# A change to a kernel

A Trainium2 kernel in raw Bass. Each change is traced through the code before it is run; then its result is given, and at the end why.

## The inputs

From the reference program:

~~~python
D_MODEL = 1024
BATCH = 1
SEQ = 1024
DEPTH = 1
DEC_BATCH = 1
DEC_SEQ = 64
PAST_LEN = 128
CHUNK = 64
SB_HEADS = 8
SB_HEAD_DIM = 128
SB_WIDTH = SB_HEADS * SB_HEAD_DIM
Q_BLOCK = 128
HG_HEADS = 8
HG_KEY_DIM = 128
HG_VAL_DIM = 128
HG_KEY_WIDTH = HG_HEADS * HG_KEY_DIM
HG_VAL_WIDTH = HG_HEADS * HG_VAL_DIM
HG_BLOCK = CHUNK // 4
LB_FLOOR = 1e-30
N_EXPERTS = 64
TOP_K = 8
N_GROUPS = 8
TOPK_GROUPS = 4
D_EXPERT = 256
D_SHARED = 256
ROUTE_SCALE = 2.5
EXPERT_BLOCK = 128
NEG_BIG = -1e9
ALPHA = (2 * DEPTH) ** 0.25
BETA = (8 * DEPTH) ** -0.25
LN_EPS = 1e-5
RMS_EPS = 1e-6
IN_SPLITS = (SB_WIDTH, SB_WIDTH, SB_WIDTH, HG_KEY_WIDTH, HG_KEY_WIDTH, HG_VAL_WIDTH, HG_VAL_WIDTH, D_MODEL, D_MODEL)
IN_WIDTH = sum(IN_SPLITS)
kernel_name = "stickbreak_hgrn2_moe_deepnorm_stream"
F32 = jnp.float32
_drawn_inputs = setup_inputs
def setup_inputs(seed: int = 0) -> dict:
    key = jax.random.key(seed)
    ks = jax.random.split(key, 24)
    def nrm(k, shape, scale):
        return jax.random.normal(k, shape, F32) * scale
    col_scale = jnp.asarray(np.concatenate(
        [np.full((s,), BETA if i in (2, 5) else 1.0, np.float32) for i, s in enumerate(IN_SPLITS)]))
    return {
        "x_prompt": nrm(ks[0], (BATCH, SEQ, D_MODEL), 1.0),
        "x_sample": nrm(ks[1], (DEC_BATCH, DEC_SEQ, D_MODEL), 1.0),
        "cache_sb_k": nrm(ks[2], (DEPTH, DEC_BATCH, PAST_LEN, SB_HEADS, SB_HEAD_DIM), 1.0),
        "cache_sb_v": nrm(ks[3], (DEPTH, DEC_BATCH, PAST_LEN, SB_HEADS, SB_HEAD_DIM), BETA),
        "state_hgrn": nrm(ks[4], (DEPTH, DEC_BATCH, HG_HEADS, HG_KEY_DIM, HG_VAL_DIM), 0.5),
        "ln_in_g": 1.0 + nrm(ks[5], (D_MODEL,), 0.02),
        "ln_in_b": nrm(ks[6], (D_MODEL,), 0.02),
        "w_in": nrm(ks[7], (DEPTH, D_MODEL, IN_WIDTH), D_MODEL ** -0.5) * col_scale,
        "w_out": nrm(ks[8], (DEPTH, SB_WIDTH, D_MODEL), SB_WIDTH ** -0.5 * BETA),
        "hg_norm": 1.0 + nrm(ks[9], (DEPTH, HG_VAL_DIM), 0.02),
        "hg_lb_logits": nrm(ks[10], (DEPTH, HG_KEY_WIDTH), 0.1),
        "ln1_g": 1.0 + nrm(ks[11], (DEPTH, D_MODEL), 0.02),
        "ln1_b": nrm(ks[12], (DEPTH, D_MODEL), 0.02),
        "w_router": nrm(ks[13], (DEPTH, D_MODEL, N_EXPERTS), D_MODEL ** -0.5),
        "router_bias": nrm(ks[14], (DEPTH, N_EXPERTS), 0.01),
        "w_exp_gate": nrm(ks[15], (DEPTH, N_EXPERTS, D_MODEL, D_EXPERT), D_MODEL ** -0.5),
        "w_exp_up": nrm(ks[16], (DEPTH, N_EXPERTS, D_MODEL, D_EXPERT), D_MODEL ** -0.5),
        "w_exp_down": nrm(ks[17], (DEPTH, N_EXPERTS, D_EXPERT, D_MODEL), D_EXPERT ** -0.5 * BETA),
        "w_sh_gate": nrm(ks[18], (DEPTH, D_MODEL, D_SHARED), D_MODEL ** -0.5),
        "w_sh_up": nrm(ks[19], (DEPTH, D_MODEL, D_SHARED), D_MODEL ** -0.5),
        "w_sh_down": nrm(ks[20], (DEPTH, D_SHARED, D_MODEL), D_SHARED ** -0.5 * BETA),
        "ln2_g": 1.0 + nrm(ks[21], (DEPTH, D_MODEL), 0.02),
        "ln2_b": nrm(ks[22], (DEPTH, D_MODEL), 0.02),
    }
def setup_inputs(seed=0):
    import zlib
    import numpy as np
    out = dict(_drawn_inputs(seed))
    spreads = {}
    factors = {'cache_sb_k': 3.578, 'state_hgrn': 8.0, 'hg_norm': 3.02, 'ln2_g': 2.749, 'ln2_b': 2.828}
    for name, (base, spread) in spreads.items():
        noise = np.random.default_rng([zlib.crc32(name.encode()), seed]).standard_normal(out[name].shape)
        drawn = base * np.exp(spread * noise) if base else spread * noise
        out[name] = __import__('jax').numpy.asarray(drawn.astype(out[name].dtype))
    for name, factor in factors.items():
        out[name] = (out[name] * factor).astype(out[name].dtype)
    return out
~~~

## The kernel

This version passes the check below. Parts that the changes do not touch are left out, as marked.

~~~python
from contextlib import ExitStack, nullcontext
import concourse.bass as bass
import numpy as np
from concourse import mybir
F32 = mybir.dt.float32
I32 = mybir.dt.int32
U32 = mybir.dt.uint32
F32R = mybir.dt.float32r
ACT = mybir.ActivationFunctionType
ALU = mybir.AluOpType
AX = mybir.AxisListType
P = 128
D = 1024
KT = D // P
SEQ, DEC, PAST = 1024, 64, 128
T = SEQ + DEC
# ... lines 17 to 23 left out
ALPHA = 2.0 ** 0.25
LN_EPS, RMS_EPS = 1e-5, 1e-6
LB_FLOOR = 1e-30
SCALE = P ** -0.5
LN_SHIFT = 50
LN2 = float(np.log(2.0))
CAP = 192
LOW = 64
LATE = 1 << 16
KEYS = 2 * SEQ
NOBODY = 4 * T
STATIC = 2
RANK_CAPS = [(4, 192), (10, 176), (17, 160), (28, 152), (42, 144), (50, 136), (NE, 128)]
QUAD = 32
GROUPS = CAP // QUAD
DEEP = 3
PLACE_CAP = [next(cap for end, cap in RANK_CAPS if r < end) for r in range(NE)]
LEAST = min(PLACE_CAP)
OVB = max(min(n * -(-(T - LEAST) // P), (T * TOPK - n * (LEAST + 1)) // P + n) for n in range(1, NE + 1)
          if n * (LEAST + 1) <= T * TOPK)
# ... lines 44 to 49 stand in the diff
    return P if t < NT - 1 else T - P * (NT - 1)
def absolute(dve, out, x):
    return dve.scalar_tensor_tensor(out=out, in0=x, scalar=-1.0, in1=x, op0=ALU.mult, op1=ALU.max)
class Chain:
    def __init__(self, eng, sem):
        self.eng, self.sem, self.n = eng, sem, 0
    def __call__(self, ins):
        self.n += 1
        ins.then_inc(self.sem, 1)
        self.eng.wait_ge(self.sem, self.n)
class Phase:
    def __init__(self, nc, names, software_dma=()):
        self.nc, self.stack = nc, ExitStack()
        self.sems = [self.stack.enter_context(nc.semaphore(n)) for n in names.split()]
        self.queued = [self.sems[names.split().index(n)] for n in software_dma]
    def __enter__(self):
        self.block_ctx = self.nc.Block()
        return self.block_ctx.__enter__(), self.sems
    def __exit__(self, *a):
        self.block_ctx.__exit__(*a)
# ... lines 70 to 96 left out
def build(nc, a, o):
    ctx = ExitStack()
    with ctx:
        def sb(name, shape, dt=F32):
            return ctx.enter_context(nc.sbuf_tensor(name, shape, dt))
# ... lines 102 to 106 left out
        ps = ctx.enter_context(nc.psum_tensor("ps", [P, 8, 512], F32))
# ... lines 108 to 110 left out
        before = sb("before", [P, P])
# ... lines 112 to 116 left out
        ys_d = dram("ys_d", [T, D])
        dest_d = dram("dest_d", [P, NT, TOPK], U32)
        picks_d = dram("picks_d", [P, NT, TOPK], U32)
        pairs_d = dram("pairs_d", [P, NT * TOPK * 2], U32)
        step_d, limit_d = dram("step_d", [P, NE]), dram("limit_d", [P, NE])
        def first_experts(stack, suffix):
            return [stack.enter_context(nc.sbuf_tensor(n + suffix, shape, dt)) for n, shape, dt in (
                ("wg", [P, 2, KT, FE], F32), ("wu", [P, 2, KT, FE], F32), ("wd", [P, 2, 2, D], F32), ("xg", [P, 2, GROUPS, D // 4], F32),
                ("tab", [P, NE, 2], U32), ("tabw", [P, NE, 2], F32), ("tb", [NE, CAP, 2], U32), ("tbf", [NE, CAP], F32),
                ("twice", [NE, 2, LOW], F32), ("tabq", [P, GROUPS, NE], U32))]
        constants(nc, ident, ones, before)
        with ExitStack() as c2:
            early = first_experts(c2, "_early")
        mix_ctx = ExitStack()
        def msb(name, shape, dt=F32):
            return mix_ctx.enter_context(nc.sbuf_tensor(name, shape, dt))
        xT = [msb(name, [P, KT, T], F32R) for name in ("xTh", "xTl")]
        woh, wol = (x[:, :, 0:D] for x in xT)
        w_raw, w_high = msb("w_mix_raw", [P, 2, KT, P]), msb("w_mix_high", [P, 2, KT, P], F32R)
# ... lines 136 to 142 stand in the diff
        with Phase(nc, " ".join((SHARED_SEMAPHORES, BRIDGE_SEMAPHORES, EXPERT_SEMAPHORES, LAST_SEMAPHORES))) as (block, sems):
            ns, nb, nl = (len(x.split()) for x in (SHARED_SEMAPHORES, BRIDGE_SEMAPHORES, LAST_SEMAPHORES))
            bridge(nc, block, sems[:ns], sems[ns:ns + nb], a, ps, ident, ones, before, st, w_raw, w_high, late, woh, wol, mT_d, xn_d, h2_d, ys_d, tok_d, plan_d,
                   gates_d, only_d, dest_d, picks_d, pairs_d, step_d, limit_d, place, order, early)
            mix_ctx.close()
            c2 = ctx.enter_context(ExitStack())
            first_experts(c2, "_reserved")
            wg, wu, wd, xg, tab, tabw, tabq = early[:6] + early[-1:]
            bufs = [wg, wu, wd, xg] + [c2.enter_context(nc.sbuf_tensor(n, shape, F32)) for n, shape in (
                ("sl", [P, 2 * CAP]), ("yo", [P, 2, 2, D]))]
            last, added = experts(nc, block, sems[:ns], sems[ns + nb:-nl], a, ps, ident, h2_d, ys_d, order, tab, tabw, tabq, bufs, c2)
            last_norm(nc, block, sems[-nl:], a, o, ps, ys_d, added, *last)
        overflow(nc, a, o, ps, ident, h2_d, ys_d, tok_d, plan_d, gates_d, only_d, dest_d, picks_d, pairs_d, step_d, limit_d, bufs, last)
        c2.close()
def constants(nc, ident, ones, before):
    with Phase(nc, "set_up") as (block, (set_up,)):
        @block.gpsimd
        def _(pool):
            pool.memset(ident[:, :], 0.0).then_inc(set_up, 1)
# ... lines 162 to 169 left out
class Weights:
    def __init__(self, nc, name, raw, high):
        self.nc, self.name, self.raw, self.high = nc, name, raw, high
    def __enter__(self):
        self.stack = ExitStack()
        self.low = self.stack.enter_context(self.nc.sbuf_tensor(self.name + "_low", [P, 2, KT, P], F32R))
# ... lines 176 to 179 left out
COLUMNS = {"q": C_SQ, "k": C_SK, "v": C_SV, "hq": C_HQ, "hf": C_HF, "hi": C_HI, "hg": C_HG, "gs": C_GS, "gh": C_GH}
PARTS = [(0, 256), (256, 256), (512, 256), (768, 256), (SEQ, DEC)]
SLOT_LEVELS = [[i for i, hw in enumerate(LEVELS) if 2 * hw <= cw] for _, cw in PARTS]
DIFFS = [2 * len(x) + 1 for x in SLOT_LEVELS]
# ... lines 184 to 193 left out
class MixerSteps:
    def __init__(self):
        self.list, self.groups, self.last, self.at = [], [], [], {}
        first = sum(([("hq", 0, i), ("v", 0, i)] for i in range(3)), [])
        self.pre = self.add(first + self.next_head(0)[6:])
        self.attn, self.pieces, self.hgrn = [], [], []
        for h in range(HEADS):
            f, i, r = (self.three(x, h) for x in ("hf", "hi", "I"))
            n = self.three("N", h - 1) if h else [None] * 3
            q = self.three("hq", h + 1) if h + 1 < HEADS else [None] * 3
# ... lines 204 to 209 left out
            for slot, step in ((8, late[0]),):
                pieces[slot].append((self.at[step], 0, KT // 2))
                whole = pieces[slot + 1].index((self.at[step], 0, KT))
                pieces[slot + 1][whole] = self.at[step], KT // 2, KT
# ... lines 214 to 234 left out
    def next_head(self, h):
        return sum((self.three(k, h) for k in ("hq", "v", "q", "k", "V", "K")), []) + [("X", h, 0)]
# ... lines 237 to 254 left out
def mixer(nc, a, o, xn_d, st, xT, w_raw, w_high, woh, wol, ps, ident, ones, before, trir, cap, masks, lbc, small, mT_d):
    S = MixerSteps()
    UN = attention_units()
# ... lines 258 to 261 left out
    Z, C, PB, OH, KE, SU = (0, 1), 2, (0, 1), 2, 3, 4
    XD = np.cumsum([0] + DIFFS).tolist()
    XE = np.cumsum([0] + EXPS).tolist()
    with ExitStack() as c:
        def sb(name, shape, dt=F32):
            return c.enter_context(nc.sbuf_tensor(name, shape, dt))
        w = c.enter_context(Weights(nc, "w_mix", w_raw, w_high))
        qT, kT, rT, bT, kh, tmp, lsa, hg, gh, gs, oT, osbT = (
            sb(n + "_m", [P, T]) for n in "qT kT rT bT kh tmp lsa hg gh gs oT osbT".split())
        hq = sb("hq_m", [P, 2, T])
        rs = hg
        vrow, krow, vi = (sb(n + "_m", [P, NT, P]) for n in "vrow krow vi".split())
        st_ = sb("states_m", [P, 4, P])
        aT, ke = sb("aT_m", [P, 2, P]), sb("ke_m", [P, 2, P])
        ckr, ckT, cv = (sb(n + "_m", [P, P]) for n in "ckr ckT cv".split())
        eb = sb("eb_m", [P, NT])
        with ExitStack() as attention_only:
            z, l = (attention_only.enter_context(nc.sbuf_tensor(n + "_m", [P, b, 512], F32)) for n, b in (("z", 5), ("l", 3)))
            sph, spl = (attention_only.enter_context(nc.sbuf_tensor(n + "_m", [P, 3, 512], F32R)) for n in ("sph", "spl"))
        with ExitStack() as entry_only:
# ... lines 282 to 288 stand in the diff
                       "z_done abs_done e_done l_done z_copied sp_done hi_done lo_done c_done arg_done w_done o_done "
                       "osb_copied pa pd diff_done exp_done eb_done qe_exp qe_done x_done p_done masked a_done ke_done ke_copied "
                       "y_done oT_copied su_done s_done sg_done silu_done g_done squares root_ready u_raw merged wo_in wo_high wo_low last_s par_in xr0 xr1 xr2 xr3 var_ready rstd_ready entry_s shift_ready normed scaled xn_ready turned x_high x_low xs0 xs1 xs2 xs3 "
                       "memo built lb_in lb_act lb_dve high_ready wo_rest row_in row_high row_low") as (block, (
                arrived0, arrived1, rounded, split, mm_done, act_read, dve_read, hn_in, ck_in, cv_in, s_in, v_out, k_out, s_out, m_out,
                z_done, abs_done, e_done, l_done, z_copied, sp_done, hi_done, lo_done, c_done, arg_done, w_done, o_done,
                osb_copied, pa, pd, diff_done, exp_done, eb_done, qe_exp, qe_done, x_done, p_done, masked, a_done, ke_done, ke_copied,
                y_done, oT_copied, su_done, s_done, sg_done, silu_done, g_done, squares, root_ready, u_raw, merged, wo_in, wo_high, wo_low, last_s,
                par_in, xr0, xr1, xr2, xr3, var_ready, rstd_ready, entry_s, shift_ready, normed, scaled, xn_ready, turned, x_high, x_low,
                xs0, xs1, xs2, xs3, memo, built, lb_in, lb_act, lb_dve, high_ready, wo_rest, row_in, row_high, row_low)):
# ... lines 299 to 305 stand in the diff
                        ps[:, 2 * (t % 2) + b, :].rearrange("p (k n) -> p k n", k=4)[:, :, 0:m])
            PA, PD = 7, 5 + NT
            staged = [w.raw[:, 0, :, :].rearrange("p k n -> p (k n)"), w.raw[:, 1, :, :].rearrange("p k n -> p (k n)"),
                      qT[:, 0:D], kT[:, 0:D], rT[:, 0:D], hq[:, HEADS % 2, 0:D],
                      vrow[:, 0:KT, :].rearrange("p t c -> p (t c)"), krow[:, 0:KT, :].rearrange("p t c -> p (t c)")]
            projected = S.last[-1]
            EARLY = 3
            older = lsa[:, 0:(HEADS - 1) * P].rearrange("p (k n) -> p k n", n=P)
            def destination(kind, h, i):
                if kind in ("V", "I", "K"):
                    rowbuf = {"V": vrow, "I": vi, "K": krow}[kind]
                    return rowbuf[:DEC, NT - 1, :] if i == 2 else rowbuf[:, 4 * i:4 * i + 4, :]
                if kind == "X":
                    return ckT[:, :]
                c0, cw = CHUNKS[i]
                if kind == "hq":
                    return hq[:, h % 2, c0:c0 + cw]
                return {"q": qT, "k": kT, "v": rT, "hf": bT, "hi": rT, "hg": hg, "gh": gh, "gs": gs, "N": rs}[kind][:, c0:c0 + cw]
            def source(n):
                kind, h, i = S.list[n]
                bank = 5 + n % 3
                if kind in ("V", "I", "K"):
                    return ps[:DEC, bank, 0:P] if i == 2 else ps[:, bank, :].rearrange("p (t c) -> p t c", t=4)
                if kind == "X":
                    return ps[:, bank, 0:P]
                return ps[:, bank, 0:CHUNKS[i][1]]
# ... lines 332 to 344 left out
            def _(sp):
# ... lines 346 to 359 left out
                def state_in(h):
                    if h:
                        sp.wait_ge(y_done, NT * h)
                        sp.wait_ge(s_done, NT * h)
                    sp.dma_start(st_[:, 2, :], a["state_hgrn"][0, 0, h, :, :]).then_inc(s_in, 16)
                def cache_keys_in(h):
                    if h:
                        sp.wait_ge(mm_done, S.at["X", h - 1, 0] + 1)
# ... lines 368 to 424 left out
                sp.wait_ge(y_done, NT * (HEADS - 1))
# ... lines 426 to 439 left out
            def _(pe):
                def fill(span):
                    fill_pieces([(n, 0, KT) for n in range(*span)])
                def fill_pieces(pieces):
                    for n, k0, k1 in pieces:
# ... lines 445 to 448 left out
                        bank = 5 + n % 3
                        if kind in COLUMNS:
# ... lines 451 to 456 left out
                            for k in range(k0, k1):
                                mm = split_product(pe, ps[:, bank, 0:cw], w.high[:, g % 2, k, :], w.low[:, g % 2, k, :],
                                                   xT[0][:, k, c0:c0 + cw], xT[1][:, k, c0:c0 + cw], k == 0, k == KT - 1)
                        elif kind == "N":
# ... lines 461 to 463 left out
                            mm = pe.matmul(ps[:, bank, 0:cw], ones[:, :], rs[:, c0:c0 + cw], start=True, stop=True)
                        elif kind == "X":
                            pe.wait_ge(ck_in, 16 * (h + 1))
                            mm = pe.transpose(ps[:, bank, 0:P], ckr[:, :], ident[:, :])
                        else:
# ... lines 469 to 471 left out
                            for t in range(4 * i, min(4 * i + 4, NT)):
                                m = rows(t)
                                mm = pe.transpose(ps[:m, bank, (t % 4) * P:(t % 4 + 1) * P], src[:, t * P:t * P + m], ident[:, :])
                        if k1 == KT:
                            mm.then_inc(mm_done, 1)
                def attention(h):
                    u0 = NU * h
                    def scores(n):
                        bank, j, qa, wd, c0, dg, first, last = UN[n]
                        if n == 0 and h == 0:
                            pe.wait_ge(x_low, 2 * NT)
                        if n == 0:
                            S.wait_evacuated(pe, read, "q", h)
                            S.wait_evacuated(pe, read, "k", h)
                            if h:
                                pe.wait_ge(masked, NT * h)
                        if n >= 2:
                            pe.wait_ge(z_copied, u0 + n - 1)
                        if j < 0:
                            S.wait_evacuated(pe, read, "X", h, 1)
# ... lines 492 to 497 left out
                    def sums(n):
# ... lines 499 to 501 left out
                        if n == 0 and h == 0:
                            pe.wait_ge(built, CONSTANTS)
# ... lines 504 to 520 left out
                    def values(n):
                        bank, j = UN[n][:2]
# ... lines 523 to 534 left out
                        pe.matmul(ps[:, bank, c0:c0 + wd], vals, z[:kr, (u0 + n) % 5, 0:wd], start=UN[n][6], stop=UN[n][7],
                                  skip_group_check=True).then_inc(o_done, 1)
                    for n in range(LEAD):
                        scores(n)
                    for n in range(NU + 1):
                        if n + LEAD < NU:
                            scores(n + LEAD)
                        fill_pieces(S.pieces[h][n])
                        if n >= 1:
                            carry(n - 1)
                        if n < NU:
                            sums(n)
                        if n >= 1:
                            values(n - 1)
                def hgrn(h):
                    def products(cn):
                        j, c0, m, slot, xo = NT * h + cn, cn * P, rows(cn), cn // 2 % 2, cn % 2 * P
                        if cn == 0:
                            pe.wait_ge(z_copied, NU * (h + 1))
                            pe.wait_ge(osb_copied, 3 * (h + 1))
# ... lines 555 to 568 stand in the diff
                        pe.transpose(ps[:m, KE, 0:P], x[:, slot, NL, xo:xo + m], ident[:, :]).then_inc(ke_done, 1)
                    def outputs(cn):
                        j, c0, m = NT * h + cn, cn * P, rows(cn)
                        off = cn % 4 * P
                        if cn == 0:
                            S.wait_evacuated(pe, read, "I", h)
                        if cn in (4, 8):
                            pe.wait_ge(oT_copied, 3 * h + cn // 4)
                        pe.wait_ge(a_done, j + 1)
                        mm = pe.matmul(ps[:, OH, off:off + m], vi[:m, cn, :], aT[:m, j % 2, 0:m], start=True, stop=cn == 0)
                        if cn:
                            if cn == 1:
                                pe.wait_ge(qe_done, h + 1)
                            if cn == NT - 1:
                                pe.wait_ge(s_in, 16 * (h + 1))
                            else:
                                pe.wait_ge(s_done, j)
                            mm = pe.matmul(ps[:, OH, off:off + m], st_[:, 2 if cn == NT - 1 else cn % 2, :], qe[:, c0:c0 + m],
                                           start=False, stop=True)
                        mm.then_inc(y_done, 1)
# ... lines 589 to 622 left out
                for k in range(FIRST):
                    pe.wait_ge(*((wo_low, k + 1) if k < EARLY else (wo_rest, k - EARLY + 1)))
                    for b in range(2):
                        if k == b == 0:
                            pe.wait_ge(masked, NT * HEADS)
# ... lines 628 to 630 left out
            def _(act):
# ... lines 632 to 669 left out
                def attention(h):
# ... lines 671 to 696 left out
                    for n in range(NU + 1):
# ... lines 698 to 720 left out
                        if n == 8:
                            act.wait_ge(pd, PD * h + 3)
                            turn(7, kh[:, :], kh[:, :], ACT.Exp, bias=lbc[:, 3, h:h + 1])
                def hgrn(h):
# ... lines 725 to 752 left out
                    for cn in range(NT):
# ... lines 754 to 764 left out
                        if cn == 5:
                            if h + 1 < HEADS:
                                S.wait_evacuated(act, read, "hq", h + 1)
                                sigmoid(lsa[:, :], hq[:, (h + 1) % 2, :])
# ... lines 769 to 774 left out
                        if cn in (3, 7, 8):
                            b, width = cn // 4 * 512 if cn < 8 else SEQ, DEC if cn == 8 else 512
                            act.wait_ge(y_done, NT * h + cn + 1)
# ... lines 778 to 805 left out
                S.wait_evacuated(act, read, "hq", 0)
                sigmoid(lsa[:, :], hq[:, 0, :])
# ... lines 808 to 830 left out
            def _(dve):
# ... lines 832 to 843 left out
                def silu_queries(h):
                    dve.wait_ge(sg_done, max(4 * h - 2, 1))
                    dve.tensor_tensor(hq[:, h % 2, :], hq[:, h % 2, :], lsa[:, :], ALU.mult).then_inc(silu_done, 1)
# ... lines 847 to 871 left out
                def attention(h):
# ... lines 873 to 876 left out
                    def front(n):
# ... lines 878 to 880 left out
                        if n == 0 and h:
                            dve.wait_ge(y_done, NT * h)
# ... lines 883 to 904 left out
                    def outputs(n):
                        if n < 0 or not UN[n][7]:
                            return
                        bank, q0 = UN[n][0], UN[n][2]
# ... lines 909 to 912 left out
                        dve.tensor_copy(osbT[:, q0:q0 + width], ps[:, bank, 0:width]).then_inc(osb_copied, 1)
# ... lines 914 to 920 left out
                    for n in range(NU + 1):
# ... lines 922 to 934 left out
                        if n == 4:
                            turn(2, dve.tensor_tensor(kh[:, :], lsa[:, :], A, ALU.subtract))
                        if n == 5:
                            turn(3, dve.scalar_tensor_tensor(out=lsa[:, :], in0=kh[:, :], scalar=lbc[:, 0, h:h + 1], in1=lsa[:, :],
# ... lines 939 to 948 left out
                def hgrn(h):
                    def seg(ap, w_, hw, side):
                        return ap[:, 0:w_].rearrange("p (g u) -> p g u", u=2 * hw)[:, :, side * hw:side * hw + hw]
                    def diffs(p):
                        c0, cw = PARTS[p]
                        e0 = p % 2
                        if p == 0:
                            dve.wait_ge(pd, PD * (h + 1))
                            dve.wait_ge(o_done, NU * (h + 1))
                        if p >= 2:
                            dve.wait_ge(p_done, NT * h + 2 * (p - 1))
                            dve.wait_ge(ke_done, NT * h + 2 * (p - 1))
                        b = bT[:, c0:c0 + cw]
                        for i in SLOT_LEVELS[p]:
                            hw = LEVELS[i]
                            mid = b.rearrange("p (g u) -> p g u", u=2 * hw)[:, :, hw - 1:hw].to_broadcast([P, cw // (2 * hw), hw])
                            for side in range(2):
                                bs, xs = seg(b, cw, hw, side), seg(x[:, e0, i, :], cw, hw, side)
                                dve.tensor_tensor(xs, *((mid, bs) if side == 0 else (bs, mid)), ALU.subtract).then_inc(diff_done, 1)
                        u = min(P, cw)
                        bs = b.rearrange("p (g u) -> p g u", u=u)
                        dve.tensor_tensor(x[:, e0, NL, 0:cw].rearrange("p (g u) -> p g u", u=u),
# ... lines 971 to 987 stand in the diff
                        if j:
                            dve.wait_ge(y_done, j)
                            dve.wait_ge(s_done, j)
                        if cn == 0:
                            if h:
                                dve.wait_ge(s_out, 32 * h)
                            dve.tensor_copy(st_[:, 1, :], ps[:, SU, 0:P]).then_inc(s_done, 1)
                            return
                        if cn == 1:
                            dve.wait_ge(eb_done, 2 * (h + 1))
                        src, dst = (cn % 2, (cn + 1) % 2) if cn < NT - 1 else (2, 3)
                        if cn == NT - 1:
                            dve.wait_ge(s_in, 16 * (h + 1))
                        dve.scalar_tensor_tensor(out=st_[:, dst, :], in0=st_[:, src, :], scalar=eb[:, cn:cn + 1], in1=ps[:, SU, 0:P],
                                                 op0=ALU.mult, op1=ALU.add).then_inc(s_done, 1)
                    lo, hi = S.hgrn[h][0]
                    diffs(0)
                    evacuate(lo, lo + 2)
                    diffs(1)
# ... lines 1007 to 1028 left out
                    for b in range(2):
                        ch(dve.bn_stats(stt[:, 6 * b:6 * b + 6], xt[:, 512 * b:512 * b + 512]))
                    ch(dve.bn_aggr(stt[:, 12:14], stt[:, 0:12]))
                    dve.tensor_scalar(stt[:, 14:15], stt[:, 13:14], LN_EPS, None, ALU.add).then_inc(var_ready, 1)
                def scale(t):
                    stt = st[:rows(t), t % 2, :]
                    dve.wait_ge(rstd_ready, t + 1)
                    ch(dve.reciprocal(stt[:, 16:17], stt[:, 15:16]))
                    dve.scalar_tensor_tensor(out=stt[:, 17:18], in0=stt[:, 12:13], scalar=-1.0, in1=stt[:, 16:17], op0=ALU.mult,
                                             op1=ALU.mult).then_inc(shift_ready, 1)
                def gain(t):
                    m = rows(t)
                    if t == 0:
                        dve.wait_ge(par_in, 32)
                    dve.wait_ge(normed, t + 1)
                    dve.tensor_tensor(xr[:m, t % 4, :], xr[:m, t % 4, :], g_in[:m, :], ALU.mult).then_inc(scaled, 1)
                def low(t):
                    for b in range(2):
                        dve.wait_ge(x_high, 2 * t + b + 1)
                        dst, src = turned_tile(xT[1], t, b)
# ... lines 1049 to 1055 stand in the diff
                    if t >= 1:
                        gain(t - 1)
                    scale(t)
                    if t >= 2:
                        low(t - 2)
                    if t in (7, 8):
                        evacuate(t - 7, t - 6)
                gain(NT - 1)
                low(NT - 2)
                low(NT - 1)
                lb = Chain(dve, lb_dve)
                dve.wait_ge(lb_in, 16)
                lg = lbc[:, 0, :]
                lb(dve.tensor_tensor(lbc[:, 1, :], lg, lg, ALU.subtract))
                evacuate(2, 6)
                dve.wait_ge(lb_act, 1)
                lb(dve.reciprocal(lbc[:, 0, :], lbc[:, 2, :]))
                lb(dve.tensor_tensor(lbc[:, 0, :], lbc[:, 0, :], lbc[:, 2, :], ALU.mult))
                lb(dve.tensor_tensor(lbc[:, 0, :], lbc[:, 0, :], lbc[:, 0, :], ALU.subtract))
                lb(dve.tensor_scalar(lbc[:, 0, :], lbc[:, 0, :], LB_FLOOR, None, ALU.max))
# ... lines 1076 to 1080 left out
                dve.wait_ge(built, CONSTANTS)
# ... lines 1082 to 1094 left out
            def _(pool):
# ... lines 1096 to 1143 left out
                def hgrn(h):
                    def times(p):
                        c0, cw = PARTS[p]
                        e0, x0 = p % 2, XE[-1] * h + XE[p]
                        def seg(ap, hw, side):
                            return ap.rearrange("p (g u) -> p g u", u=2 * hw)[:, :, side * hw:side * hw + hw]
                        for i in SLOT_LEVELS[p]:
                            if i in (0, 4):
                                pool.wait_ge(exp_done, x0 + 1 + i // 4)
                            for side in range(2):
                                q = (kh[:, c0:c0 + cw], hq[:, h % 2, c0:c0 + cw])[side]
                                xs = seg(x[:, e0, i, 0:cw], LEVELS[i], side)
                                pool.tensor_tensor(xs, xs, seg(q, LEVELS[i], side), ALU.mult).then_inc(x_done, 1)
                        pool.wait_ge(exp_done, XE[-1] * h + XE[p + 1])
                        pool.tensor_tensor(x[:, e0, NL, 0:cw], x[:, e0, NL, 0:cw], kh[:, c0:c0 + cw], ALU.mult).then_inc(x_done, 1)
# ... lines 1159 to 1164 left out
                    pool.tensor_tensor(qe[:, :], qe[:, :], hq[:, h % 2, :], ALU.mult).then_inc(qe_done, 1)
# ... lines 1166 to 1175 left out
                            if h == HEADS - 1:
                                break
                            pool.wait_ge(silu_done, 2 * h + 3)
                            pool.wait_ge(sg_done, 4 * h + 5)
                            pool.tensor_tensor(gh[:, :], gh[:, :], hg[:, :], ALU.mult).then_inc(g_done, 1)
                            pool.wait_ge(osb_copied, 3 * (h + 1))
                            pool.tensor_tensor(gs[:, :], gs[:, :], osbT[:, :], ALU.mult).then_inc(g_done, 1)
                def shift(t):
                    m = rows(t)
                    if t == 0:
                        pool.wait_ge(par_in, 32)
                    pool.wait_ge(scaled, t + 1)
                    pool.tensor_tensor(xr[:m, t % 4, :], xr[:m, t % 4, :], b_in[:m, :], ALU.add).then_inc(xn_ready, 1)
                n = 0
                def keep(ap, at, pattern, cm):
                    nonlocal n
                    pool.affine_select(out=ap, in_=ap, compare_op=ALU.is_ge, fill=0.0, base=at, pattern=pattern,
                                       channel_multiplier=cm).then_inc(built, 1)
                    n += 1
# ... lines 1195 to 1201 stand in the diff
                pool.wait_ge(memo, 3)
                keep(tri[:, 0, :], 0, [[-1, P]], 1)
                keep(tri[:, 1, :], -1, [[1, P]], -1)
                pool.tensor_copy(trir[:, :, :], tri[:, :, :]).then_inc(built, 1)
                n += 1
                for t in range(NT):
# ... lines 1208 to 1217 stand in the diff
                for h in range(HEADS):
                    attention(h)
                    hgrn(h)
    return staged[LATE:]
SHARED_SEMAPHORES = "kept yo0 yo1 yo2 yo3 xi0 xi1 stored0 stored1 y_left y_right x_clear tab_s early_in"
BRIDGE_SEMAPHORES = ("r_in par_in m_in0 m_in1 x_in0 x_in1 m_first wo_low first_high first_low m_high m_low mm_done sum_done dve_s var_ready root_ready scaled y_ready t_done h_copied "
                     "r_done s_done chosen_done routed pos_done slot_read dest_done sent filled w_in g_done u_done sl_done h_done d_done pooled "
                     "cnt_done ranked ordered planned tb_in tb_f tbT_done")
EXPERT_SEMAPHORES = ("x_g_in0 x_g_in1 x_g_in2 x_u_in0 x_u_in1 x_u_in2 x_d_in0 x_d_in1 x_dh x_dl x_xt_done x_g_done x_u_done x_s_done x_h_s "
                     "x_h_high x_h_done x_d_done x_y_ready x_w_ready x_st0 x_st1 x_h2_clear x_y_merged")
def bridge(nc, block, both, sems, a, ps, ident, ones, before, st, w_raw, w_high, late, woh, wol, mT_d, xn_d, h2_d, ys_d, tok_d, plan_d, gates_d, only_d,
           dest_d, picks_d, pairs_d, step_d, limit_d, place, order, early):
    ewg, ewu, ewd, exg, tab, tabw, tb, tbf, twice, tabq = early
    FILL = SLOTS // P
    with ExitStack() as c:
        def sb(name, shape, dt=F32):
            return c.enter_context(nc.sbuf_tensor(name, shape, dt))
        mT, parts = w_raw, (w_high, sb("mTs", [P, 2, HEADS, P], F32R))
        gcol, bcol = sb("gcol1", [P, D]), sb("bcol1", [P, D])
# ... lines 1237 to 1249 left out
        only = sb("only", [P, NE])
# ... lines 1251 to 1257 left out
        cnt, slot = sb("cnt", [P, 4, NE]), sb("slot", [P, NE])
# ... lines 1259 to 1266 left out
        NUM, BASE, STEP, _ = (num[:, k, :] for k in range(4))
# ... lines 1268 to 1274 left out
        HALF = HEADS // 2
# ... lines 1276 to 1285 left out
        def _(sp):
            def m_load(t):
# ... lines 1288 to 1290 left out
                if t == 1:
                    sp.dma_start(mT[:, 1, 0:HALF, :], mT_d[:, 0:HALF, P:2 * P]).then_inc(m_first, 16)
                    sp.dma_start(mT[:, 1, HALF:, :], mT_d[:, HALF:, P:2 * P]).then_inc(m_in[1], 16)
# ... lines 1294 to 1349 left out
        def _(pe):
# ... lines 1351 to 1359 left out
            def project(t, b):
# ... lines 1361 to 1369 left out
                for k in range(HEADS):
                    if b == 0 and t == 1 and k == HALF:
# ... lines 1372 to 1413 left out
            def half_hidden(n, wt, bank, done):
                f, ci = gu[n]
                c0, cw = CHUNKS[ci]
                for k in range(KT):
                    mm = pe.matmul(ps[:, bank, 0:cw], wt[:, k, f * P:(f + 1) * P], xT[:, k, c0:c0 + cw], start=k == 0, stop=k == KT - 1)
                mm.then_inc(done, 1)
            def gate(n, bank_read=None, times=0):
# ... lines 1421 to 1424 left out
                if f == 0:
                    pe.wait_ge(h_copied, 2 * -(-sum(CHUNKS[ci]) // P))
# ... lines 1427 to 1534 left out
        def _(dve):
# ... lines 1536 to 1558 left out
            def route(t):
# ... lines 1560 to 1587 left out
                ch(dve.tensor_reduce(tot[:m, 0:1], gates[:m, t, :], AX.X, ALU.add))
# ... lines 1589 to 1592 left out
            def slots(t):
# ... lines 1594 to 1597 left out
                ch(dve.tensor_scalar(slot[:m, :], pos, float(CAP), float(LATE), ALU.is_ge, ALU.mult))
                dve.tensor_tensor(slot[:m, :], slot[:m, :], pos, ALU.add).then_inc(slot_read, 1)
                dve.wait_ge(slot_read, t + 1)
                ch(dve.tensor_tensor(slot[:m, :], slot[:m, :], key_base[:m, :], ALU.add))
                ch(dve.tensor_tensor(slot[:m, :], slot[:m, :], chosen[:m, t, :], ALU.mult))
                ch(dve.max(last_key[:m, :], slot[:m, :]))
                ch(dve.max_index(picks[:m, t, :], last_key[:m, :], slot[:m, :]))
# ... lines 1605 to 1610 left out
                dve.tensor_reduce(pairs[:m, t, :, 1].bitcast(F32), prod[:m, :, :], AX.X, ALU.add).then_inc(dest_done, 1)
# ... lines 1612 to 1618 left out
            def ranks():
# ... lines 1620 to 1629 left out
                ch(dve.tensor_reduce(place_col[:NE, :], more[:NE, :], AX.X, ALU.add))
                ch(dve.tensor_scalar(fewer[:NE, :], key[:NE, :], key_col[:NE, 0:1], None, ALU.is_lt))
                dve.tensor_scalar(place[:NE, :], NUM[:NE, :], place_col[:NE, 0:1], None, ALU.is_equal).then_inc(ranked, 1)
            def blocks():
# ... lines 1634 to 1657 left out
                ch(dve.tensor_reduce(planf[:, 0:1], cnt[:, 0, :], AX.X, ALU.add))
# ... lines 1659 to 1679 left out
            split_low(dve, parts[1][:, 1, 0:HALF, :], mT[:, 1, 0:HALF, :], parts[1][:, 0, 0:HALF, :]).then_inc(first_low, 1)
            dve.wait_ge(m_high, 1)
            split_low(dve, parts[1][:, 1, HALF:, :], mT[:, 1, HALF:, :], parts[1][:, 0, HALF:, :]).then_inc(m_low, 1)
# ... lines 1683 to 1754 left out
        def _(act):
# ... lines 1756 to 1786 left out
            def high(t):
                m = rows(t)
                if t == 1:
                    act.wait_ge(m_first, 16)
                    split_high(act, parts[1][:, 0, 0:HALF, :], mT[:, 1, 0:HALF, :]).then_inc(first_high, 1)
                    act.wait_ge(m_in[1], 16)
                    split_high(act, parts[1][:, 0, HALF:, :], mT[:, 1, HALF:, :]).then_inc(m_high, 1)
# ... lines 1794 to 1946 left out
def experts(nc, block, both, sems, a, ps, ident, h2_d, ys_d, order, tab, tabw, tabq, bufs, stack):
# ... lines 1948 to 1951 left out
    upto = [sum(tiles[:e]) for e in range(NE + 1)]
    of_buffer = [[sum(tiles[r] for r in range(b, e, 2)) for e in range(NE + 1)] for b in range(2)]
    gathered = [[sum(groups[r] for r in range(b, e, 2)) for e in range(NE + 1)] for b in range(2)]
    doubles = [upto[e] - e for e in range(NE + 1)]
    GB, UB, DB = (0, 1), (2, 3), (4, 5, 6, 7)
    with nullcontext(stack) as c:
        def sb(name, shape, dt=F32):
            return c.enter_context(nc.sbuf_tensor(name, shape, dt))
# ... lines 1960 to 1965 left out
        with ExitStack() as before_sums:
            last_planes = before_sums.enter_context(nc.sbuf_tensor("last_planes", [P, 2, 2, 2, D], F32R))
# ... lines 1968 to 1984 left out
        def hidden_parts(e, first, at):
            b, c2 = e % 2, second[e]
            src = hT[:, 0:2 * PLACE_CAP[e]].rearrange("p (f n) -> p f n", f=2)
            out = [(first[:, b, :, :], src[:, :, 0:P])]
            if c2:
                out.append((h2[:, b, :, at:at + c2], src[:, :, P:]))
# ... lines 1991 to 2056 left out
        def _(pe):
            def gate_up(e, which=(GATE, UP)):
# ... lines 2059 to 2063 left out
                for raw, arrived, bank, read, done in [both[n] for n in which]:
# ... lines 2065 to 2068 left out
                    for f in range(2):
                        for k in range(KT):
                            mm = pe.matmul(ps[:, bank[e % 2], f * cap:(f + 1) * cap], raw[e % DEEP][:, k, f * P:(f + 1) * P],
# ... lines 2072 to 2160 left out
        def _(dve):
# ... lines 2162 to 2168 left out
            def merge(e):
                b, c2 = e % 2, second[e]
                if not c2:
                    return
                for q in range(2):
                    dve.wait_ge(y_ready, 2 * upto[e] + 3 + q)
                    out = yo[:c2, b, 1, q * 512:(q + 1) * 512]
                    dve.scalar_tensor_tensor(out=out, in0=ps[:c2, DB[2 + q], :], scalar=wcol[:c2, b, 1:2], in1=out, op0=ALU.mult,
# ... lines 2177 to 2356 left out
def late_slots(nc, tok_d, dest_d, picks_d, pairs_d, step_d, limit_d, spare):
    with ExitStack() as c:
        def sb(name, shape, dt=F32):
            return c.enter_context(nc.sbuf_tensor(name, shape, dt))
# ... lines 2361 to 2363 left out
        lim, pf, df, before = (spare[:, D + k * NT * TOPK:D + (k + 1) * NT * TOPK] for k in range(4))
        hot, prod = (spare[:, k * TOPK * NE:(k + 1) * TOPK * NE].rearrange("p (k e) -> p k e", k=TOPK) for k in range(2))
        with Phase(nc, "lin numbered ldve placed lout", ("lout",)) as (block, (lin, numbered, ldve, placed, lout)):
# ... lines 2367 to 2373 left out
            def _(dve):
# ... lines 2375 to 2379 left out
                for t in range(NT):
# ... lines 2381 to 2385 left out
                    ch(dve.tensor_reduce(df[:, mine], prod[:, :, :], AX.X, ALU.add))
                    ch(dve.tensor_tensor(prod[:, :, :], hot[:, :, :], limit[:, :].unsqueeze(1).to_broadcast(B), ALU.mult))
                    ch(dve.tensor_reduce(lim[:, mine], prod[:, :, :], AX.X, ALU.add))
# ... lines 2389 to 2414 left out
def overflow(nc, a, o, ps, ident, h2_d, ys_d, tok_d, plan_d, gates_d, only_d, dest_d, picks_d, pairs_d, step_d, limit_d, bufs, last):
    wg, wu, wd, xg, sl, yo = bufs
    with ExitStack() as c:
        idx = c.enter_context(nc.sbuf_tensor("oidx", [P, 2], U32))
        gr, on, pr = (c.enter_context(nc.sbuf_tensor(n, [P, NE], F32)) for n in ("ogr", "oon", "opr"))
        wt_ = c.enter_context(nc.sbuf_tensor("ow", [P, 1], F32))
        xgT = last[2][:, 0:1, :].rearrange("p a (k n) -> p a k n", k=KT)
        hT = c.enter_context(nc.sbuf_tensor("ohT", [P, 2, P], F32))
        total = nc.values_load(plan_d[OVB:OVB + 1, 0:1], min_val=0, max_val=OVB)
        c.enter_context(nc.If(total > 0))
        late_slots(nc, tok_d, dest_d, picks_d, pairs_d, step_d, limit_d, last[2][:, 1:3, :].rearrange("p t d -> p (t d)"))
        with nc.Fori(0, OVB) as i:
            with nc.If(i < total):
                with Phase(nc, "oin ocl ox ot ocp ogu os oh od osc oy oout oblocks", ("ox", "oout")) as (block, (
# ... lines 2429 to 2457 left out
                    def _(pe):
# ... lines 2459 to 2464 left out
                        for wt, bank in ((wg, 2), (wu, 3)):
                            for f in range(2):
                                for k in range(KT):
                                    mm = pe.matmul(ps[:, bank, f * P:(f + 1) * P], wt[:, 0, k, f * P:(f + 1) * P], xgT[:, 0, k, 0:P],
# ... lines 2469 to 2482 left out
                    def _(dve):
# ... lines 2484 to 2493 left out
                        dve.tensor_reduce(wt_[:, :], pr[:, :], AX.X, ALU.add).then_inc(osc, 1)
# ... lines 2495 to 2523 left out
~~~

## The check

Each version is built for the chip and then run in the instruction-level simulator with its race detector on. The run must end, and the outputs must be finite and agree with the reference within bounds. A version can fail by a data race, a semaphore race, a deadlock, NaN or inf, wrong values, a read of memory that it has not written, or a refusal by the build. The simulator fills memory that was never written with NaN and refuses most reads of bytes that still belong to an earlier tile. The race detector takes semaphore waits and drains, with what follows from them, as order. Queue order serves between TensorE's matmuls and transposes, except in the row-tile case below; on another engine it does not order a compute instruction's write after an earlier compute instruction's read, whatever the distance. It also counts as data races, when nothing orders them, two engines on one PSUM bank and 32-partition quadrant, reads included; two matmuls from different row tiles of one tiling mode into one bank and quadrant; and two Pool instructions in which different Q7 cores both read or both write the same 16 partitions, the cores being counted from each operand's start partition. A wait on an engine's compute instruction covers its earlier compute instructions. Most reads of SBUF or PSUM bytes last written under another tensor's name are refused, padding included.

## Change 1, to the kernel above

~~~diff
--- before.py
+++ after.py
@@ -44,6 +44,8 @@
 SLOTS = NE * CAP + OVB * P
 LEVELS = [1, 2, 4, 8, 16, 32, 64]
 NL = len(LEVELS)
+HALF = 64
+PLANES = 1 + sum(2 * hw <= HALF for hw in LEVELS)
 CHUNKS = [(0, 368), (368, 368), (736, 352)]
 (C_SQ, C_SK, C_SV, C_HQ, C_HF, C_HI, C_HG, C_GS, C_GH) = range(0, 9 * D, D)
 def rows(t):
@@ -136,7 +138,7 @@
         with ExitStack() as c2:
             trir = c2.enter_context(nc.sbuf_tensor("trir", [P, 2, P], F32R))
             cap = c2.enter_context(nc.sbuf_tensor("cap", [P, P], F32))
-            masks = c2.enter_context(nc.sbuf_tensor("masks", [P, NL + 1, P], F32))
+            masks = c2.enter_context(nc.sbuf_tensor("masks", [P, PLANES, HALF], F32))
             lbc = c2.enter_context(nc.sbuf_tensor("lbc", [P, 4, HEADS], F32))
             small = c2.enter_context(nc.sbuf_tensor("small", [P, 2], F32))
             late = mixer(nc, a, o, xn_d, st, xT, w_raw, w_high, woh, wol, ps, ident, ones, before, trir, cap, masks, lbc, small, mT_d)
@@ -282,7 +284,8 @@
             xr = entry_only.enter_context(nc.sbuf_tensor("xr_m", [P, 4, D], F32))
             g_in, b_in = (entry_only.enter_context(nc.sbuf_tensor(n + "_m", [P, D], F32)) for n in ("g_in", "b_in"))
             tri = entry_only.enter_context(nc.sbuf_tensor("tri", [P, 2, P], F32))
-        x, pm = sb("x_m", [P, 2, NL + 1, 256]), sb("pm_m", [P, 2, NL + 1, P])
+            whole = entry_only.enter_context(nc.sbuf_tensor("whole_masks", [P, PLANES, P], F32))
+        x, pm = sb("x_m", [P, 2, NL + 1, 256]), sb("pm_m", [P, 2, PLANES, HALF])
         qe = sb("qe_m", [P, T])
         epsc, hn = small[:, 0:1], small[:, 1:2]
         with Phase(nc, "arrived0 arrived1 rounded split mm_done act_read dve_read hn_in ck_in cv_in s_in v_out k_out s_out m_out "
@@ -299,7 +302,7 @@
             read = (act_read, dve_read)
             arrived = (arrived0, arrived1)
             x_in, x_out = (xr0, xr1, xr2, xr3), (xs0, xs1, xs2, xs3)
-            CONSTANTS = 3 + 3 * NL + 2
+            CONSTANTS = 3 + 3 * (PLANES - 1) + 2 + 2
             def turned_tile(part, t, b):
                 m = rows(t)
                 return (part[:, 4 * b:4 * b + 4, t * P:t * P + m],
@@ -555,14 +558,19 @@
                             pe.wait_ge(arg_done, NU * (h + 1))
                         if cn % 2 == 0:
                             pe.wait_ge(x_done, XD[-1] * h + XD[cn // 2 + 1])
-                        if j:
-                            pe.wait_ge(masked, j)
-                        pe.matmul(ps[:m, PB[0], 0:m], kh[:, c0:c0 + m], hq[:, h % 2, c0:c0 + m], start=True, stop=True)
-                        for i in SLOT_LEVELS[cn // 2]:
-                            xs = x[:, slot, i, xo:xo + m]
-                            if 2 * LEVELS[i] <= m:
-                                mm = pe.matmul(ps[:m, PB[(i + 1) // 4], (i + 1) % 4 * P:(i + 1) % 4 * P + m], xs, xs,
-                                               start=True, stop=True)
+                        if j >= 2:
+                            pe.wait_ge(masked, j - 1)
+                        bank = PB[j % 2]
+                        for b in range(0, m, HALF):
+                            pe.matmul(ps[b:b + HALF, bank, 0:HALF], kh[:, c0 + b:c0 + b + HALF], hq[:, h % 2, c0 + b:c0 + b + HALF],
+                                      start=True, stop=True)
+                        for i in range(PLANES - 1):
+                            for b in range(0, m, HALF):
+                                xs = x[:, slot, i, xo + b:xo + b + HALF]
+                                mm = pe.matmul(ps[b:b + HALF, bank, (i + 1) * HALF:(i + 2) * HALF], xs, xs, start=True, stop=True)
+                        if m == P:
+                            mm = pe.matmul(ps[0:HALF, bank, PLANES * HALF:(PLANES + 1) * HALF], x[:, slot, NL - 1, xo:xo + HALF],
+                                           x[:, slot, NL - 1, xo + HALF:xo + P], start=True, stop=True)
                         mm.then_inc(p_done, 1)
                         if j:
                             pe.wait_ge(ke_copied, j)
@@ -971,17 +979,20 @@
                                           bs[:, :, u - 1:u].to_broadcast([P, cw // u, u]), bs, ALU.subtract).then_inc(diff_done, 1)
                     def scores(cn):
                         j, m = NT * h + cn, rows(cn)
-                        s = NL + 1 if m == P else NL
                         dve.wait_ge(p_done, j + 1)
                         if j >= 2:
                             dve.wait_ge(a_done, j - 1)
-                        pp = ps[:m, PB[0]:PB[1] + 1, :].rearrange("p b (l t) -> p (b l) t", l=4)[:, 0:s, 0:m]
-                        dve.tensor_tensor(pm[:m, j % 2, 0:s, 0:m], pp, masks[:m, 0:s, 0:m], ALU.mult).then_inc(masked, 1)
+                            dve.wait_ge(y_done, j - 1)
+                        planes = ps[:m, PB[j % 2], 0:PLANES * HALF].rearrange("p (l t) -> p l t", l=PLANES)
+                        mm = dve.tensor_tensor(pm[:m, j % 2, :, :], planes, masks[:m, :, :], ALU.mult)
+                        if m == P:
+                            mm = dve.tensor_copy(aT[0:HALF, j % 2, HALF:P], ps[0:HALF, PB[j % 2], PLANES * HALF:(PLANES + 1) * HALF])
+                        mm.then_inc(masked, 1)
                         dve.wait_ge(masked, j + 1)
-                        if j >= 2:
-                            dve.wait_ge(y_done, j - 1)
-                        dve.tensor_reduce(aT[:m, j % 2, 0:m], pm[:m, j % 2, 0:s, 0:m].rearrange("p l t -> p t l"), AX.X,
-                                          ALU.add).then_inc(a_done, 1)
+                        for b in range(0, m, HALF):
+                            mm = dve.tensor_reduce(aT[b:b + HALF, j % 2, b:b + HALF],
+                                                   pm[b:b + HALF, j % 2, :, :].rearrange("p l t -> p t l"), AX.X, ALU.add)
+                        mm.then_inc(a_done, 1)
                     def state(cn):
                         j = NT * h + cn
                         dve.wait_ge(su_done, j + 1)
@@ -1049,7 +1060,8 @@
                         split_low(dve, dst, src, turned_tile(xT[0], t, b)[0]).then_inc(x_low, 1)
                 ch = Chain(dve, entry_s)
                 dve.memset(tri[:, :, :], 1.0).then_inc(memo, 1)
-                dve.memset(masks[:, :, :], 1.0).then_inc(memo, 1)
+                dve.memset(whole[:, :, :], 1.0).then_inc(memo, 1)
+                dve.memset(aT[HALF:P, :, 0:HALF], 0.0)
                 dve.memset(small[:, 0:1], RMS_EPS).then_inc(memo, 1)
                 for t in range(NT):
                     statistics(t)
@@ -1195,7 +1207,7 @@
                     pool.wait_ge(built, n)
                 def level(i):
                     hw = LEVELS[i]
-                    v = masks[:, i + 1, :].rearrange("p (g u) -> p g u", u=2 * hw)
+                    v = whole[:, i + 1, :].rearrange("p (g u) -> p g u", u=2 * hw)
                     keep(v, 0, [[-2 * hw, P // (2 * hw)], [0, 2 * hw]], 1)
                     keep(v, hw - 1, [[2 * hw, P // (2 * hw)], [0, 2 * hw]], -1)
                     keep(v, -hw, [[0, P // (2 * hw)], [1, 2 * hw]], 0)
@@ -1208,10 +1220,13 @@
                     shift(t)
                     if t == 0:
                         split_due(0)
-                    if 1 <= t < 8:
+                    if 1 <= t < PLANES:
                         level(t - 1)
-                keep(masks[:, 0, :], 0, [[1, P]], -1)
-                keep(masks[:, 0, :], 0, [[-1, P]], 1)
+                keep(whole[:, 0, :], 0, [[1, P]], -1)
+                keep(whole[:, 0, :], 0, [[-1, P]], 1)
+                for b in range(0, P, HALF):
+                    pool.tensor_copy(masks[b:b + HALF, :, :], whole[b:b + HALF, :, b:b + HALF]).then_inc(built, 1)
+                    n += 1
                 assert n == CONSTANTS
                 for i in range(*S.pre):
                     split_due(i)
~~~

### Trace

1. The hunks in order.
- Constants: `HALF = 64`; `PLANES` = 1 + six levels (hw 1 to 32) = 7.
- `masks` shrinks to [128, 7, 64].
- New `whole` [128, 7, 128] inside `entry_only`; `pm` shrinks to [128, 2, 7, 64].
- `CONSTANTS` goes from 3 + 21 + 2 = 26 to 3 + 18 + 2 + 2 = 25.
- TensorE `products`: one bank `PB[j % 2]` per tile, 64-wide matmuls, the wait on `masked` relaxed to j - 1.
- VectorE `scores`: multiply, a new copy into `aT[0:64, j % 2, 64:128]`, reductions per half, the `y_done` wait moved up.
- VectorE entry: memset of `whole` (on `memo`), memset of `aT[64:128, :, 0:64]` with no increment.
- Pool `level` works on `whole`.
- Pool: six levels, two diagonal `keep`s, two copies from `whole` into `masks` on `built`.

2. `built` count. Two `keep`s on `tri`, the `trir` copy: 3. `1 <= t < PLANES` gives t = 1..6, levels 0..5, three `keep`s each: 18, total 21. Two diagonal `keep`s: 23. Two copies: 25. The assert holds, and `built >= CONSTANTS` is reachable for TensorE and VectorE.

3. Order of the Pool copies after the `keep`s. `keep` ends with `pool.wait_ge(built, n)`, so the first copy starts after increment 23 and `whole` is complete. `pool.wait_ge(memo, 3)` covers the memset of `whole`, which is the second of three `memo` increments.

4. The two Pool copies against each other. The loop body is `pool.tensor_copy(masks[b:b + HALF, :, :], whole[b:b + HALF, :, b:b + HALF]).then_inc(built, 1)` and `n += 1`. Unlike `keep`, it has no wait. Copy one covers partitions 0-63, copy two 64-127. The check counts cores from each operand's start partition: in copy one cores 0-3 take partitions 0-63; in copy two cores 0-3 take partitions 64-127. Do different cores both read or both write the same 16 partitions? The partition sets are disjoint, so no 16-partition group is touched by both copies. This pair is clean.

5. The copies against their other Pool neighbours. Before them the last `keep` is waited for. After them comes `split_due(i)`, whose body is left out, then `attention(0)` on Pool, also left out. The earlier `split_due(0)` and `shift(8)` precede a `keep` whose wait covers earlier Pool instructions. The next Pool instruction after copy two matters: a 128-partition instruction gives partitions 64-127 to cores 4-7, while copy two gives them to cores 0-3. If the rule means the same partitions of the same bytes, `masks` and `whole` are not touched again by Pool and nothing conflicts. Whether `split_due` issues Pool compute or waits on `built` is in lines left out, so no finding rests here.

6. Lifetime of `whole`. It is freed with `entry_only`, and `x`, `pm`, `qe` take those bytes. In fp32 per partition: `xr` 16384 B, `g_in` and `b_in` 8192 B, `tri` 1024 B, so `whole` lies at 25600..29184 of the region. The attention buffers `z`, `l`, `sph`, `spl` take 10240 + 6144 + 6144 + 6144 = 28672 B of the same region, so `whole` overlaps `spl` (22528..28672), as `tri` (24576..25600) does. `x` takes 0..16384, `pm` 16384..19968, `qe` 19968..24320. Who writes `spl` first, and is it after the copies read `whole`? VectorE has `dve.wait_ge(built, CONSTANTS)` before its head loop, and 25 includes both copies. A VectorE writer is therefore ordered. The writers of `spl` are left out; slot 1 of `spl` starts at 24576 and slot 2 at 26624, so `whole` lies in slots 1 and 2. A Pool writer would need its own wait, which cannot be seen. The peak of the region grows from 28672 or the old 16384 + 8192 + 4352 = 28928 to 29184, while `masks` drops from 4096 to 1792 B: a net saving.

7. TensorE matmuls. Operands `kh[:, ...64]`, `hq[:, ...64]` and `xs` start at partition 0 with K = 128, so all are one row tile. Outputs `ps[0:64]` and `ps[64:128]` are column tiles at 0 and 64, legal starts. Columns: plane 0 at 0..64, planes 1..6 at 64..448, the cross block at 448..512: exactly one bank. Each is start and stop, nothing accumulates, so clearing written-bits harms no sum. For cn = 8, m = 64: only b = 0, no cross block; `SLOT_LEVELS[4]` for width 64 is levels 0..5, all written in `x`.

8. Bank reuse. Tile j writes bank j % 2 after `masked >= j - 1`, the increment of tile j - 2, now carried by the copy (or by the multiply when m = 64); a wait on it covers the earlier multiply. Tile 0 uses bank 0, tile 1 bank 1, tile 2 waits `masked >= 1`. With NT = 9, j = 8 uses bank 0, j = 9 (h = 1, cn = 0) bank 1 and waits 8. VectorE reads bank j % 2 while TensorE writes the other. At cn = 0 the waits on `z_copied`, `osb_copied`, `arg_done` free the banks from attention. At cn = 1 they precede in the TensorE queue. Attention of the next head waits `masked >= NT * h`, all tiles read.

9. VectorE reads of PSUM. `planes` covers columns 0..448 on `:m` partitions, all written for m = 128 and m = 64. The copy reads partitions 0-63, columns 448..512, written when m == P. One PSUM input each, with `masks` in SBUF.

10. `pm` and `aT`. The multiply overwrites `pm[j % 2]` after `a_done >= j - 1`, now carried by the last reduce of tile j - 2, which covers both. The copy writes `aT[j % 2]` after `y_done >= j - 1`, moved ahead of it, so the matmul reading that slot is finished. The reduces follow `masked >= j + 1`. The `outputs` matmul waits `a_done >= j + 1`, covering copy and reduces. The zero block `aT[64:128, :, 0:64]` is written once under the name `aT`, which lives outside the freed stacks; the following `memo` increment and every later `a_done` cover it. No later printed write touches that block, and m = 64 reads only `aT[:64, ., 0:64]`.

11. Values. Level hw = 64 kept rows s < 64 and columns t >= 64: lhsT is side 0 (key side, columns xo..xo+64), rhs side 1 (query side). The new cross matmul is precisely that block, with no mask needed. Lower levels are block diagonal within 64, and `whole[b:b+64, :, b:b+64]` supplies those blocks. The sum per half equals the old sum.

12. Weighing. Counts, banks, shapes and values close on printed lines. The riskiest new accesses are the unwaited Pool copies reading `whole`, whose bytes attention reuses; `dve.wait_ge(built, CONSTANTS)` and the TensorE wait on `built` close that for the printed engines, and the copies use disjoint partitions. The remaining risk lies in Pool and ScalarE lines left out. The forecast is a pass.

Verdict before the run: it passes the check (chance of passing: 66 in 100).

### Result

The version failed with a data race.

~~~text
RaceCondition: Serialization hazard (Pool instruction with Q7 core 0 reading SBUF partitions 64-79 then Pool instruction with Q7 core 4 reading SBUF partitions 64-79): the earlier instruction is Pool instruction #49 and engine Pool is only synchronized with Pool instructions through #47 when the current instruction issues; two Q7 cores both reading, or both writing, the same 16 SBUF partitions at the same time can corrupt data and hang the Pool engine (seen on trn2 hardware). Make the Pool engine wait for the earlier instruction's completion before it issues the current one.
Earlier instruction:
I-15344 :  PL TensorCopy out=[dt.float32@masks_set+28672:[[448, 64], [1, 448]]] in=[dt.float32@whole_masks_set+57408:[[896, 64], [128, 7], [1, 64]]]  update:S[built]++1
Current instruction:
I-15347 :  PL TensorCopy wait:S[mm_done]>=5 out=[dt.float32r@w_mix_high_set:[[2048, 128], [1, 1024]]] in=[dt.float32@w_mix_raw_set:[[2048, 128], [1, 1024]]]  update:S[rounded]++1
~~~

## Trying a fix

The message pairs Pool instruction #49, the `tensor_copy` from `whole[64:128]` into `masks`, with the current `tensor_copy` of `w_mix_raw` into `w_mix_high`. Cores count from the operand's start partition, so core 0 reads partitions 64-79 in the first and core 4 in the second. Step 5 saw this split but wrongly asked for common bytes; the rule asks only for common partitions. The change's loop `for b in range(0, P, HALF):` increments `built` without waiting, so Pool is synchronized only through #47, the last `keep`. The `mm_done` wait is TensorE's and does not cover #49. As the message puts it, a repair can make Pool wait for copy two before its next compute instruction. One wait after the loop suffices: the two copies cover disjoint partitions, and every `keep` already waits.

~~~diff
--- before.py
+++ after.py
@@ -1228,4 +1228,5 @@
                     pool.tensor_copy(masks[b:b + HALF, :, :], whole[b:b + HALF, :, b:b + HALF]).then_inc(built, 1)
                     n += 1
+                pool.wait_ge(built, n)
                 assert n == CONSTANTS
                 for i in range(*S.pre):
~~~

After the loop `n` is 25, and only Pool's own `keep`s and copies raise `built`, so the new wait is reachable and ends after both copies. Every later Pool instruction then starts with them complete, whichever cores serve partitions 64-127. No count or buffer changes. The remaining risk is a second fault behind the first, in the shared bytes of `whole` and `spl` or in the per-tile banks; the printed waits cover these, so a pass is likely. Chance of passing: 86 in 100.

The patched version passed the check.

The run confirms that one `pool.wait_ge(built, n)` after the loop cures the fault; the patched version was not run on a chip. The wait is real order: copy two ends before Pool issues anything later. The two copies may still overlap each other, which their disjoint partitions allow. What is given up is any overlap of the copies with the Pool work after them. No other printed Pool operand shows the same slip. The forecast's "the printed waits cover these" says too much for `spl`: its writers stand in lines left out, so for them only the passing run speaks.

## Why change 1 failed

The rule comes from the check's description and the message: cores are counted from each operand's start partition, and two different cores may not both read, or both write, the same 16 partitions unordered.

In the original kernel the last constant before `split_due(i)` was made by a `keep`, which ends in `pool.wait_ge(built, n)`.

The message reports corruption and hangs on trn2. The Trainium skill, "GPSIMD Engine Reference", agrees that consecutive Pool instructions are no barrier between cores.

The trace in hindsight. Step 5 stood on the fault and let it go. It noted that "a 128-partition instruction gives partitions 64-127 to cores 4-7, while copy two gives them to cores 0-3", then answered itself with "If the rule means the same partitions of the same bytes, `masks` and `whole` are not touched again by Pool and nothing conflicts." That reading was assumed: the check speaks of "the same 16 partitions", with no condition on bytes or tensor.

The printed Pool `tensor_tensor` lines show that full-height instructions are the usual form, and the copies' loop has no wait, so a race deserved to outrank a pass.

Step 12 repeated "the copies use disjoint partitions", which holds between the two copies and says nothing of the instruction after them. The counts in steps 2, 6 and 7 recount correctly, and the patched version showed no second fault in the check. Two sentences of step 6 go against its own numbers, though the verdict does not turn on them: `x`, `pm` and `qe` end at 24320 B and so take none of the bytes of `whole`, which start at 25600 B, and the last 512 B of `whole` lie past `spl`, not in its slots 1 and 2.

To carry over. When a change adds a Pool instruction with an operand that starts at another partition than the operands of the Pool instructions around it, look for a pair in which different cores both read, or both write, the same 16 partitions, and check that Pool waits for the earlier instruction of the pair before it issues the later one. The checker compares partitions and cores, so different tensors do not clear the pair.
